# Two attention layers, gated linear recurrence, dilated attention and a feed-forward block

A Trainium2 kernel in raw Bass, and a series of changes to it. Each change is traced through the code, then its result is given.

`plan()` lays out one list, `STEPS`, of weight blocks, bank drains, norms, attention half-steps and recurrence parts, and the tensor, scalar and vector queues each walk that list in order. Dense products accumulate in PSUM banks 0 to 3 from a weight ring of four slots, while scores, transposes and attention outputs of diff, sb and fox use banks named by `S0`, `S1`, `BT` and `BO`. Attention is pipelined over units `n`: scores for unit `n`, transposes for `n - 1` and value products for `n - 2` share a step. Each bank has a `bank_full` and a `bank_free` semaphore, and `USE` records the counts that `full`, `drained` and `earlier` wait for. Further semaphores such as `s_pv_done`, `s_soft` and `s_rms` order the SBUF tiles between the engines.

## The inputs

The reference program's inputs, by name, type and shape:

~~~text
x: float32 [1, 512, 1024]
w_in: float32 [2, 1024, 6152]
forget_bias: float32 [2, 8]
diff_lambda: float32 [2, 4, 64]
diff_subln: float32 [2, 128]
w_out: float32 [2, 1536, 1024]
pre_norm: float32 [2, 1024]
post_norm: float32 [2, 1024]
positions_2: int32 [1, 512]
pre_mix_norm_2: float32 [1, 1024]
w_in_2: float32 [1, 1024, 8704]
conv_w_2: float32 [1, 4, 1024]
conv_b_2: float32 [1, 1024]
w_rg_2: float32 [1, 16, 64, 64]
b_rg_2: float32 [1, 1024]
w_ig_2: float32 [1, 16, 64, 64]
b_ig_2: float32 [1, 1024]
lru_lambda_2: float32 [1, 1024]
w_lru_proj_2: float32 [1, 1024, 1024]
w_attn_proj_2: float32 [1, 512, 1024]
w_out_2: float32 [1, 1024, 1024]
post_mix_norm_2: float32 [1, 1024]
pre_ffn_norm_2: float32 [1, 1024]
w_ffn_gate_2: float32 [1, 1024, 2816]
w_ffn_up_2: float32 [1, 1024, 2816]
w_ffn_down_2: float32 [1, 2816, 1024]
post_ffn_norm_2: float32 [1, 1024]
~~~

## The kernel

This version passes the check below. Parts that the changes do not touch are left out, as marked.

~~~python
import math
import numpy as np
import concourse.bass as bass
from concourse import mybir
S, D, P = 512, 1024, 128
TT, DC = S // P, D // P
DEPTH, HD = 2, 64
KINDS = ("diff", "sb", "fox")
ROT1, ROT2 = 16, 32
H2, G2 = 4, 3
D_FF = 2816
FC = D_FF // P
NEG = -1e30
EPS = 1e-6
BC = 2
COLS = 512
RING = 4
LAM_INIT = [0.8 - 0.6 * math.exp(-0.3 * l) for l in range(DEPTH)]
HEADS_AT = {"diff": (10, 13, 16, 18), "sb": (11, 13, 16, 18), "fox": (12, 14, 16, 18), "dil": (8, 13, 17, 18)}
ATT_STEPS = 19
NORM_CHUNKS = (range(DC // 2), range(DC // 2, DC))
S0, S1, BT, BO = 4, 5, 6, 7
MASKS = ("causal", "strict", "chunk", "prev", "mod4d", "mod4", "mod16d", "mod16")
def plan():
    groups, steps, blocks = [], [], []
    def dense(tag, rows, orient, **more):
        g = dict(tag=tag, n=rows // BC, orient=orient, index=len(groups), first=len(blocks), **more)
        groups.append(g)
        out = []
        for k in range(g["n"]):
            out.append(("block", len(blocks), len(groups) - 1, k, (0, 1, 2, 3)))
            blocks.append((len(groups) - 1, k))
        out.append(("drain", len(groups) - 1))
        return out
    def weave(segments, others):
        out, at = [], 0
        for dense_steps, upto in segments:
            rest = [half for st in dense_steps
                    for half in ([st[:4] + ((0, 1),), st[:4] + ((2, 3),)] if st[0] == "block" else [st])]
            n, seen = sum(st[0] == "block" for st in rest), 0
            for i, other in enumerate(others[at:upto]):
                while rest and (seen < math.ceil(n * (i + 1) / (upto - at)) or rest[0][0] != "block"):
                    seen += rest[0][0] == "block"
                    out.append(rest.pop(0))
                out.append(other)
            out += rest
            at = upto
        return out
    def tile_by_tile(dense_steps):
        *rest, one, two, drain = dense_steps
        return rest + [blk[:4] + ((j,),) for j in range(4) for blk in (one, two)] + [drain]
    def attention(l, kind):
        return [("att", l, kind, n, part) for n in range(ATT_STEPS) for part in range(2)]
    def project(tag, l, ki, m=0):
        turn = KINDS[ki] == "diff" and tag == "qk"
        out = dense(tag, DC, "tok" if turn or tag == "v" else "feat", l=l, kind=KINDS[ki], ki=ki, m=m)
        return out + ([("rope", len(groups) - 1)] if turn else [])
    def output(l, ki):
        return [st for m in range(2) for st in dense("o", 4, "tok", l=l, kind=KINDS[ki], ki=ki, m=m)]
    for l in range(DEPTH):
        steps.append(("norm", l))
        if l > 0:
            steps.append(("spill", l))
        steps += project("qk", l, 0, 0)
        steps.append(("forget", l))
        steps += project("qk", l, 0, 1) + project("v", l, 0)
        for ki, kind in enumerate(KINDS):
            more = ki + 1 < len(KINDS)
            done = 2 * HEADS_AT[kind][0]
            if ki == 0:
                parts = [(project("g", l, 0) + project("v", l, 1), done)]
            else:
                parts = [(output(l, ki - 1) + project("qk", l, ki, 1), 15), (project("g", l, ki), done)]
            ahead = project("qk", l, ki + 1, 0) if more else []
            parts.append((ahead + (project("v", l, 2) if ki == 1 else []), 2 * ATT_STEPS))
            steps += weave(parts, attention(l, kind))
        steps.append(("xback", l))
        steps += tile_by_tile(output(l, len(KINDS) - 1))
        steps.append(("post", l))
    steps.append(("norm", 2))
    steps.append(("spill", 2))
    steps += dense("xr", DC, "feat", m=0)
    lru = [("lru", part, c) for part in ("decide", "decay", "scale", "scan") for c in range(DC)]
    parts = [(dense("xr", DC, "feat", m=1), DC // 2), (dense("gr", DC, "feat", m=0, which=0), DC),
             (dense("gr", DC, "feat", m=1, which=0), 2 * DC), (dense("gate", DC, "feat", m=0, which=0), 3 * DC + 3),
             (dense("gate", DC, "feat", m=1, which=0), 3 * DC + 6)]
    first_mix = dense("mix", DC, "feat", m=0, which=0)
    steps += weave(parts + [(first_mix[:2], len(lru))], lru) + first_mix[2:]
    steps += dense("mix", DC, "feat", m=1, which=0)
    steps.append(("angles",))
    for g in range(G2):
        for tag in ("q2", "k2"):
# ... lines 93 to 121 left out
    maps = 0
    def take(key, bank, signal=True):
        use[key] = (bank, used[bank], full[bank] + 1 if signal else None)
        used[bank] += 1
        full[bank] += 1 if signal else 0
    marks, count = {}, {}
    def mark(name, key):
        count[name] = count.get(name, 0) + 1
        marks[name, key] = count[name]
# ... lines 131 to 187 left out
def unit_maps(kind):
    return range(3 if kind == "dil" else 2)
def value_maps(kind):
    return {"diff": range(1), "dil": range(3)}.get(kind, range(2))
STEPS, GROUPS, BLOCKS, USE, MARKS = plan()
NB = len(BLOCKS)
def build(nc, x, wstream, w_ff, f_bias, lam_vec, subln, gains, post_gains, masks, ident_in, sel_in, rope1, positions,
          inv_freq, conv_w, conv_b, w_gates, b_gates, lru_lambda, x_spill, out):
    f32, f32r, bf16, i32 = mybir.dt.float32, mybir.dt.float32r, mybir.dt.bfloat16, mybir.dt.int32
    ALU, ACT, AX = mybir.AluOpType, mybir.ActivationFunctionType, mybir.AxisListType
# ... lines 198 to 240 left out
    PAD = 4
# ... lines 242 to 278 left out
    bank = [nc.alloc_psum_tensor(f"bank{i}", [P, S], f32) for i in range(8)]
    s_high_done = nc.alloc_semaphore("high_done")
    s_low_done = nc.alloc_semaphore("low_done")
    s_block_used = nc.alloc_semaphore("block_used")
    s_consts = nc.alloc_semaphore("consts")
    s_first = nc.alloc_semaphore("first")
    s_dve_step = nc.alloc_semaphore("dve_step")
    s_act_step = nc.alloc_semaphore("act_step")
    s_rows_max = nc.alloc_semaphore("rows_max")
    s_sticks = nc.alloc_semaphore("sticks")
    s_qk_high = nc.alloc_semaphore("qk_high")
    s_v_high = nc.alloc_semaphore("v_high")
    s_p_high = nc.alloc_semaphore("p_high")
    s_soft = nc.alloc_semaphore("soft")
    s_pv_done = nc.alloc_semaphore("pv_done")
    s_rms = nc.alloc_semaphore("rms")
    s_y_high = nc.alloc_semaphore("y_high")
    s_y_low = nc.alloc_semaphore("y_low")
    x_in = [nc.alloc_semaphore(f"x_in{t}") for t in range(TT)]
    s_x_new = nc.alloc_semaphore("x_new")
    s_h_scale = nc.alloc_semaphore("h_scale")
    s_h_rows = nc.alloc_semaphore("h_rows")
    s_norm_high = nc.alloc_semaphore("norm_high")
    s_gain_in = nc.alloc_semaphore("gain_in")
    s_roped = nc.alloc_semaphore("roped")
    s_ff_split = nc.alloc_semaphore("ff_split")
    s_ff_log = nc.alloc_semaphore("ff_log")
    s_ck_ready = nc.alloc_semaphore("ck_ready")
    s_lam_dots = nc.alloc_semaphore("lam_dots")
    s_lam_exp = nc.alloc_semaphore("lam_exp")
    s_spilled = nc.alloc_semaphore("spilled")
    s_wg_in = nc.alloc_semaphore("wg_in")
    s_conv_done = nc.alloc_semaphore("conv_done")
    s_ix_done = nc.alloc_semaphore("ix_done")
    s_exp_done = nc.alloc_semaphore("exp_done")
    s_am_done = nc.alloc_semaphore("am_done")
    s_mult_done = nc.alloc_semaphore("mult_done")
    s_lru_val = nc.alloc_semaphore("lru_val")
    s_lru_high = nc.alloc_semaphore("lru_high")
    s_lru_low = nc.alloc_semaphore("lru_low")
    s_lam_log = nc.alloc_semaphore("lam_log")
    s_lam8_ready = nc.alloc_semaphore("lam8_ready")
    s_ang_ready = nc.alloc_semaphore("ang_ready")
    s_sin_done = nc.alloc_semaphore("sin_done")
    s_mix_high = nc.alloc_semaphore("mix_high")
    s_mix_low = nc.alloc_semaphore("mix_low")
    s_hid_val = nc.alloc_semaphore("hid_val")
    s_hid_high = nc.alloc_semaphore("hid_high")
    s_hid_low = nc.alloc_semaphore("hid_low")
    s_x_back = nc.alloc_semaphore("x_back")
    s_stored = nc.alloc_semaphore("stored")
    s_y_scale = nc.alloc_semaphore("y_scale")
    s_setup = nc.alloc_semaphore("setup")
    loaded = [nc.alloc_semaphore(f"loaded{i}") for i in range(RING)]
    bank_full = [nc.alloc_semaphore(f"bank_full{i}") for i in range(8)]
    bank_free = [nc.alloc_semaphore(f"bank_free{i}") for i in range(8)]
    def full(key):
        return bank_full[USE[key][0]], USE[key][2]
    def drained(key):
        return bank_free[USE[key][0]], USE[key][1] + 1
    def earlier(key):
        return bank_free[USE[key][0]], USE[key][1]
# ... lines 341 to 344 left out
    def bank_of(key):
        return bank[USE[key][0]]
    def freed(key):
        return bank_free[USE[key][0]]
    def filled(key):
        return bank_full[USE[key][0]]
    def group(tag, **m):
        return next(g for g in GROUPS if g["tag"] == tag and all(g.get(k) == v for k, v in m.items()))
    def group_drained(g):
        return [drained(("dense", g["index"], j)) for j in range(4)]
    def group_turned(g):
        return [drained(("rope", g["index"], j)) for j in range(4)]
    def geometry(kind, a, i):
        first = max(i - 1, 0) if kind == "dil" and a == 0 else 0
        return first, i + 1 - first
    def mask_of(kind, a, i, kb):
# ... lines 361 to 364 left out
        return {"diff": "chunk", "sb": "strict", "fox": "causal"}[kind] if kb == i else None
    def row_tile(kind, n):
        return n % 4 if kind == "dil" else 3 - n % 4
    def p_slot(kind, n, a):
        return (n % 2) * (3 if kind == "dil" else 2) + a
# ... lines 370 to 375 left out
    LAST = [group("o", l=l, ki=len(KINDS) - 1, m=1)["index"] for l in range(DEPTH)]
    LAST += [group("o2", m=1)["index"], group("down", m=1)["index"]]
    AFTER_NORM = {("qk", 0, 0, 0): 0, ("qk", 1, 0, 0): 1, ("xr", 0, 0, 0): 2, ("ffn", 0, 0, 0): 3}
# ... lines 379 to 399 left out
    def ready(pe, l, kind, m=0):
        if kind == "dil":
            for g in range(G2):
                for done_tile in group_turned(group("q2", g=g)):
                    pe.wait_ge(*done_tile)
                for done_tile in group_turned(group("k2", g=g)):
                    pe.wait_ge(*done_tile)
            return
        for done_tile in (group_turned if kind == "diff" else group_drained)(group("qk", l=l, kind=kind, m=m)):
            pe.wait_ge(*done_tile)
        if kind == "fox":
            pe.wait_ge(s_ck_ready, l + 1)
# ... lines 412 to 415 left out
    FIRST = [(ident, ident_in), (g_pre, gains)]
    CONSTS = [(mask_b, masks), (sel, sel_in), (wff, w_ff),
              (fb, f_bias), (lv, lam_vec), (sub_g, subln), (rope_1, rope1), (posi, positions),
              (invf, inv_freq), (cw, conv_w), (cb, conv_b), (bg, b_gates), (lam8[:, 0], lru_lambda)]
    def whole(t):
        return t if isinstance(t, bass.AP) else t[tuple(slice(None) for _ in t.shape)]
    with nc.Block() as block:
# ... lines 423 to 460 left out
        def _(pe):
# ... lines 462 to 470 left out
            def product(b, gi, k, tiles):
                g = GROUPS[gi]
                A, w = operand(g), w_hl[:, b % RING]
                if tiles[0] == 0:
# ... lines 475 to 477 left out
                    if g["tag"] == "mix":
                        if g["which"] == 0:
                            pe.wait_ge(s_lru_low, last)
                        else:
                            pe.wait_ge(*drained(("Y", 2, "dil", last - 1)))
                    if g["tag"] == "o2":
                        pe.wait_ge(s_mix_low, last)
                    if g["tag"] == "down":
                        pe.wait_ge(s_hid_low, last)
                if tiles[0] == 0 and (g["tag"], g.get("l", 0), g.get("ki", 0), g.get("m", 0)) in AFTER_NORM:
                    for c in range(k * BC, (k + 1) * BC):
                        pe.wait_ge(*drained(("norm", AFTER_NORM[g["tag"], g.get("l", 0), g.get("ki", 0), g.get("m", 0)], c)))
                if tiles[0] == 0:
                    pe.wait_ge(s_low_done, b + 1)
                for j in tiles:
# ... lines 493 to 496 left out
                    for cc in range(BC):
                        c, feat = k * BC + cc, g["orient"] == "feat"
                        ws, as_ = (js, slice(None)) if feat else (slice(None), js)
                        mm = three(bank[j][:, :], (w[:, 0, cc, ws], w[:, 1, cc, ws]),
                                   (A[:, c, 0, as_], A[:, c, 1, as_]), feat,
                                   start=(c == 0), stop=(c == g["n"] * BC - 1))
                    if k == g["n"] - 1 and j < 3:
                        mm.then_inc(filled(("dense", gi, j)), 1)
                if tiles[-1] == 3:
                    mm.then_inc(s_block_used, 1)
            def keep_busy(done, n):
                pe.wait_ge(*drained(done))
                for _ in range(n):
                    pe.matmul(bank[0][:, :], mask_b[:, len(MASKS), :], mask_b[:, 0:4, :].rearrange("p a n -> p (a n)"),
                              start=True, stop=True)
            def norm_turn(i, part):
                if i > 0 and part == 0:
                    keep_busy(("dense", LAST[i - 1], 0), 10)
                for c in NORM_CHUNKS[part]:
                    if earlier(("norm", i, c))[1] > 0:
                        pe.wait_ge(*earlier(("norm", i, c)))
                for t in range(TT):
                    if part == 0 and i > 0 and t > 0:
                        keep_busy(("dense", LAST[i - 1], 0), 5)
                    if part == 0:
                        pe.wait_ge(s_h_rows, i * TT + t + 1)
                    for c in NORM_CHUNKS[part]:
                        tr = pe.matmul(bank_of(("norm", i, c))[:, t * P:(t + 1) * P], x_res[:, t, c * P:(c + 1) * P],
                                       diag[:, t, :], start=True, stop=True)
                        if t == TT - 1:
                            tr.then_inc(filled(("norm", i, c)), 1)
                if i > 0 and part == 0:
                    keep_busy(("dense", LAST[i - 1], 0), 4)
            def forget(l):
                if earlier(("ff", l))[1] > 0:
                    pe.wait_ge(*earlier(("ff", l)))
                to = bank_of(("ff", l))
                pe.wait_ge(s_ff_split, l + 1)
                for c in range(DC):
                    mm = three(to[0:8, :], (wff_hl[:, 0, c], wff_hl[:, 1, c]), (act_hl[:, c, 0, :], act_hl[:, c, 1, :]),
                               True, start=(c == 0), stop=(c == DC - 1))
                mm.then_inc(filled(("ff", l)), 1)
            def rope_turn(gi, nth):
                pe.wait_ge(s_roped, nth)
                if nth == 1:
                    pe.wait_ge(s_first, 16 * len(FIRST))
                for j in range(4):
                    if earlier(("rope", gi, j))[1] > 0:
# ... lines 545 to 549 left out
            def scores(l, kind, n):
                p, i = n // 4, row_tile(kind, n)
                for a in unit_maps(kind):
                    first, nb = geometry(kind, a, i)
                    if earlier(("S", l, kind, n, a))[1] > 0:
                        pe.wait_ge(*earlier(("S", l, kind, n, a)))
                    to = bank_of(("S", l, kind, n, a))
                    rows, keys = slice(i * P, (i + 1) * P), slice(first * P, (first + nb) * P)
                    if kind == "dil":
                        pe.matmul(to[:, 0:nb * P], q2[:, a * H2 + p, rows], k2[:, a * H2 + p, keys], start=True, stop=False)
                    else:
                        pe.matmul(to[:, 0:nb * P], q_dup[:, p, a, rows], k_hl[:, p, a, keys], start=True, stop=False)
                        pe.matmul(to[:, 0:nb * P], q_low[:, p, a, rows], k_hl[:, p, a, keys], start=False, stop=False)
                    if kind == "fox":
                        pe.matmul(to[:, 0:nb * P], sel_r[:, 2 * p + a:2 * p + a + 1].broadcast_to([P, P]), ck[:, 0:nb * P],
                                  start=False, stop=False)
                    masked = [kb for kb in range(first, first + nb) if mask_of(kind, a, i, kb)]
                    for kb in masked:
                        cols = slice((kb - first) * P, (kb - first + 1) * P)
                        mm = pe.matmul(to[:, cols], mask_b[:, len(MASKS), :],
                                       mask_b[:, MASKS.index(mask_of(kind, a, i, kb)), :],
                                       start=False, stop=(kb == masked[-1]))
                    mm.then_inc(filled(("S", l, kind, n, a)), 1)
            def turn(l, kind, n, a):
                _, nb = geometry(kind, a, row_tile(kind, n))
                if earlier(("T", l, kind, n, a))[1] > 0:
                    pe.wait_ge(*earlier(("T", l, kind, n, a)))
                to = bank_of(("T", l, kind, n, a))
                pe.wait_ge(*drained(("S", l, kind, n, 1 if kind == "diff" else a)))
                for kb in range(nb):
                    tr = pe.transpose(to[:, kb * P:(kb + 1) * P],
                                      probs[:, p_slot(kind, n, a), kb * P:(kb + 1) * P], ident[:, :])
                tr.then_inc(filled(("T", l, kind, n, a)), 1)
            def values(l, kind, n):
                p, i = n // 4, row_tile(kind, n)
                if earlier(("O", l, kind, n))[1] > 0:
                    pe.wait_ge(*earlier(("O", l, kind, n)))
                to = bank_of(("O", l, kind, n))
                for a in value_maps(kind):
                    first, nb = geometry(kind, a, i)
                    pe.wait_ge(*drained(("T", l, kind, n, a)))
                    slot = USE["map", l, kind, n, a] % 3
                    for kb in range(nb):
                        keys = slice(kb * P, (kb + 1) * P)
                        if kind in ("sb", "fox"):
                            v, o = vhl[:, kb, 2 * p + a], to[:, a * P:(a + 1) * P]
                            pe.matmul(o, pt_hl[:, slot, 0, keys], v.rearrange("p h d -> p (h d)"),
                                      start=(kb == 0), stop=False)
                            mm = pe.matmul(o[:, HD:P], pt_hl[:, slot, 1, keys], v[:, 1, :],
                                           start=False, stop=(kb == nb - 1))
                            continue
                        v, at_ = (v2, (a * H2 + p) * P) if kind == "dil" else (vv, p * P)
                        mm = pe.matmul(to[:, 0:P], probs_t[:, slot, keys], v[:, first + kb, at_:at_ + P],
                                       start=(a == 0 and kb == 0),
                                       stop=(a == value_maps(kind)[-1] and kb == nb - 1))
                    mm.then_inc(s_pv_done, 1)
            def heads_turn(l, kind, p):
                if earlier(("Y", l, kind, p))[1] > 0:
                    pe.wait_ge(*earlier(("Y", l, kind, p)))
                to = bank_of(("Y", l, kind, p))
                pe.wait_ge(*drained(("O", l, kind, 4 * p + 3)))
                for i in range(TT):
                    tr = pe.transpose(to[:, i * P:(i + 1) * P], y_tok[:, p, i, :], ident[:, :])
# ... lines 613 to 624 left out
            for st in STEPS:
# ... lines 626 to 631 left out
                elif st[0] == "ropeturn":
                    ropes += 1
                    rope_turn(st[1], ropes)
                    if ropes == 1:
                        pe.wait_ge(s_consts, 16 * len(CONSTS))
                elif st[:2] == ("lru", "decide"):
                    gates(st[2])
                elif st[0] == "att":
                    _, l, kind, n, part = st
                    if part == 0:
                        if n == 0:
                            ready(pe, l, kind)
                        if n == 2:
                            values_ready(pe, l, kind)
                        if n == 8 and kind != "dil":
                            ready(pe, l, kind, 1)
                        if n < 16:
                            scores(l, kind, n)
                        if kind == "fox" and 13 <= n < 18:
                            keep_busy(("dense", group("g", l=l, kind=kind)["index"], 0), 4)
                        if 0 <= n - 1 < 16:
                            turn(l, kind, n - 1, 0)
                        if 0 <= n - 2 < 16:
                            values(l, kind, n - 2)
                    else:
                        if kind == "fox" and 13 <= n < 18:
                            keep_busy(("dense", group("g", l=l, kind=kind)["index"], 0), 4)
                        if 0 <= n - 1 < 16:
                            for a in value_maps(kind)[1:]:
                                turn(l, kind, n - 1, a)
                        if n in HEADS_AT[kind]:
                            heads_turn(l, kind, HEADS_AT[kind].index(n))
        @block.scalar
        def _(act):
            step = [0]
            def link(ins):
                step[0] += 1
                ins.then_inc(s_act_step, 1)
                act.wait_ge(s_act_step, step[0])
# ... lines 671 to 690 left out
            def norm(i):
                if i == 0:
                    act.preload_act_table_set("natural_log_exp_and_others")
                    act.wait_ge(s_setup, 1)
                    for t in range(TT):
                        norm_row(0, t)
                    act.wait_ge(s_first, 16 * len(FIRST))
                act.dma_start(g_post[:, :], post_gains[i:i + 1, :].partition_broadcast(P)).then_inc(s_gain_in, 16)
                if i > 0:
# ... lines 700 to 705 left out
            def forget(l):
                act.wait_ge(*drained(("ff", l)))
                link(nc.scalar.activation(ff_log, ff_in, ACT.Abs))
                link(nc.scalar.activation(ff_log, ff_log, ACT.Exp, scale=-1.0))
                nc.scalar.activation(ff_log, ff_log, ACT.Ln, bias=ones[0:8, 0:1]).then_inc(s_ff_log, 1)
                act.wait_ge(s_lam_dots, l + 1)
                nc.scalar.activation(lam[:, 2:4], lam[:, 0:2], ACT.Exp).then_inc(s_lam_exp, 1)
# ... lines 713 to 811 left out
            def turned(l, kind, n, a):
                _, nb = geometry(kind, a, row_tile(kind, n))
                m = USE["map", l, kind, n, a]
                act.wait_ge(*full(("T", l, kind, n, a)))
                if m > 2:
                    act.wait_ge(s_pv_done, m - 2)
                ps = bank_of(("T", l, kind, n, a))[:, 0:nb * P]
                if kind in ("sb", "fox"):
                    nc.scalar.activation(pt_hl[:, m % 3, 0, 0:nb * P], ps, ACT.Copy).then_inc(s_p_high, 1)
                    return
                nc.scalar.activation(probs_t[:, m % 3, 0:nb * P], ps, ACT.Copy).then_inc(freed(("T", l, kind, n, a)), 1)
            def row_rms(l, n):
                act.wait_ge(s_pv_done, USE["map", l, "diff", n, 0] + 1)
                link(nc.scalar.activation(y_sq[:, :], bank[BO][:, 0:P], ACT.Square, accum_out=stat[:, 16:17]))
                link(nc.scalar.activation(stat[:, 17:18], stat[:, 16:17], ACT.Ln, bias=eps[:, 0:1], scale=1.0 / P))
                nc.scalar.activation(stat[:, 18 + n % 2:19 + n % 2], stat[:, 17:18], ACT.Exp, scale=-0.5)\
                    .then_inc(s_rms, 1)
            def heads(l, kind, p):
# ... lines 830 to 833 left out
                else:
                    act.wait_ge(*drained(("Y", l, kind, p)))
                    src = y_tmp[:, :]
                if p == 0 and (l, kind) != (0, KINDS[0]):
                    act.wait_ge(s_block_used, o_end(l, kind))
                nc.scalar.activation(y_hl[:, p, 0, :], src, ACT.Copy).then_inc(s_y_high, 1)
            def lru(part, c):
# ... lines 841 to 853 left out
                elif part == "decay":
                    act.wait_ge(*drained(("r", c)))
                    if c == 0:
                        act.wait_ge(s_lam8_ready, 1)
# ... lines 858 to 867 left out
            def first_half(i):
# ... lines 869 to 872 left out
                for t in range(TT):
                    act.wait_ge(*drained(("dense", LAST[i] - 1, t)))
                    link(nc.scalar.activation(probs[:, 0, :], y[:, t, 0:D // 2], ACT.Square,
                                              accum_out=stat[:, 40 + t:41 + t]))
                link(nc.scalar.activation(stat[:, 44:48], stat[:, 40:44], ACT.Identity, bias=eps[:, 0:1], scale=1.0 / D))
            def post(i):
# ... lines 879 to 881 left out
                for t in range(TT):
                    act.wait_ge(*drained(("dense", LAST[i], t)))
                    row_scale(y, t, 20, stat[:, 44 + t:45 + t]).then_inc(s_y_scale, 1)
                    if i < 3 and t > 0:
# ... lines 886 to 888 left out
            for st in STEPS:
# ... lines 890 to 931 left out
                elif st[0] == "xback":
                    act.wait_ge(s_pv_done, USE["map", st[1], "fox", 15, 1] + 1)
                    src = x_spill if st[1] else x.rearrange("b (t p) d -> p (b t) d", p=P)
                    act.dma_start(x_res[:, :, :], src).then_inc(s_x_back, 16)
# ... lines 936 to 940 left out
                elif st[0] == "mixsplit":
                    for c in range(4 * st[1], 4 * st[1] + 4):
                        act.wait_ge(*drained(("dense", group("mix", m=st[1], which=1)["index"], c % 4)))
                        nc.scalar.activation(act_hl[:, c, 0, :], mix[:, c, :], ACT.Copy).then_inc(s_mix_high, 1)
                elif st[0] == "post":
                    post(st[1])
        @block.vector
        def _(dve):
            step = [0]
            def link(ins):
                step[0] += 1
                ins.then_inc(s_dve_step, 1)
                dve.wait_ge(s_dve_step, step[0])
# ... lines 954 to 960 left out
            def setup_constants():
                dve.wait_ge(s_consts, 16 * len(CONSTS))
                link(nc.vector.tensor_copy(sel_r[:, :], sel[:, :]))
                for l in range(DEPTH):
# ... lines 965 to 971 left out
            def norm(i):
                if i == 0:
                    dve.wait_ge(s_first, 16 * len(FIRST))
                    for t in range(TT):
                        norm_row(0, t)
# ... lines 977 to 990 left out
            def forget(l):
                dve.wait_ge(*full(("ff", l)))
                ps = bank_of(("ff", l))
                nc.vector.tensor_scalar(ff_in, ps[0:8, :], fb[0:8, l:l + 1], None, ALU.add).then_inc(freed(("ff", l)), 1)
                dve.wait_ge(s_lam_exp, l + 1)
                link(nc.vector.tensor_tensor(lam[:, 5:6], lam[:, 3:4], lam[:, 2:3], ALU.subtract))
                link(nc.vector.tensor_scalar(lam[:, 4:5], lam[:, 5:6], -LAM_INIT[l], None, ALU.add))
                dve.wait_ge(s_ff_log, l + 1)
                dve.wait_ge(*drained(("ff", l)))
                link(nc.vector.scalar_tensor_tensor(out=ff_in, in0=ff_in, scalar=0.0, in1=ff_log,
                                                    op0=ALU.min, op1=ALU.subtract))
                link(nc.vector.tensor_tensor_scan(ckf[0:8, :], ones[0:8, 0:1].broadcast_to([8, S]), ff_in,
                                                  0.0, ALU.mult, ALU.subtract))
                link(nc.vector.tensor_copy(ck[0:8, :], ckf[0:8, :]))
                nc.vector.tensor_tensor(ck[32:40, :], ckf[0:8, :], ck[0:8, :].bitcast(f32), ALU.subtract)\
                    .then_inc(s_ck_ready, 1)
                dve.wait_ge(s_ck_ready, l + 1)
            def drain(gi, tiles=range(4)):
# ... lines 1009 to 1023 left out
                for j in tiles:
# ... lines 1025 to 1029 left out
                    if tag == "o":
# ... lines 1031 to 1033 left out
                        else:
                            dve.wait_ge(*drained(("dense", group("o", l=g["l"], ki=g["ki"] - 1, m=g["m"])["index"], j)))
                            nc.vector.tensor_tensor(dst, ps[:, :], dst, ALU.add).then_inc(done, 1)
                    elif tag == "o2":
# ... lines 1038 to 1040 left out
                    elif tag == "mix":
                        gates = group("gate", m=g["m"], which=g["which"])["index"]
                        dve.wait_ge(*drained(("dense", gates, j)))
                        dst = mix[:, 4 * g["m"] + j, :]
                        if g["which"] == 0:
                            nc.vector.tensor_tensor(dst, ps[:, :], dst, ALU.mult).then_inc(done, 1)
                        else:
                            link(nc.vector.tensor_tensor(y_tmp[:, :], ps[:, :], sig[:, 4 * g["m"] + j, :], ALU.mult))
                            nc.vector.tensor_tensor(dst, dst, y_tmp[:, :], ALU.add).then_inc(done, 1)
                            dve.wait_ge(*drained(("dense", gi, j)))
                    elif tag == "ffn":
                        n = 2 * g["m"] + j - 2
                        dve.wait_ge(*drained(("dense", gi, j - 2)))
                        if n - 1 > 0:
                            dve.wait_ge(s_hid_low, n - 1)
# ... lines 1056 to 1061 left out
            def qk_low(g, j, key):
                p, heads_ = 2 * g["m"] + j // 2, (slice(0, HD), slice(HD, P))
                dve.wait_ge(s_qk_high, MARKS["qk_high", (g["index"], j)])
                ps = bank_of(key)
                for a, rows in enumerate(heads_):
# ... lines 1067 to 1078 left out
            def rope(gi, nth):
                g = GROUPS[gi]
                for t in range(TT):
                    dve.wait_ge(*drained(("dense", gi, t)))
                if g["tag"] in ("q2", "k2"):
                    dve.wait_ge(s_sin_done, 1)
# ... lines 1085 to 1099 left out
            def stick(l, kind, n, a):
                _, nb = geometry(kind, a, row_tile(kind, n))
                row = probs[:, p_slot(kind, n, a), 0:nb * P - 1]
                ps = bank_of(("S", l, kind, n, a))
                back = ps[:, 0:nb * P][:, ::-1]
                dve.wait_ge(s_sticks, MARKS["sticks", (l, kind, n, a)])
                link(nc.vector.tensor_tensor_scan(back, back, zero[:, 0:1].broadcast_to([P, nb * P]), 1.0, ALU.mult, ALU.add))
                nc.vector.tensor_tensor(row, ps[:, 1:nb * P], row, ALU.mult).then_inc(freed(("S", l, kind, n, a)), 1)
            def maxima(l, kind, n):
                par = n % 2
                for a in unit_maps(kind):
                    _, nb = geometry(kind, a, row_tile(kind, n))
                    dve.wait_ge(*full(("S", l, kind, n, a)))
                    ps = bank_of(("S", l, kind, n, a))
                    if kind == "dil":
                        link(nc.vector.tensor_reduce(stat[:, 32 + a:33 + a], ps[:, 0:nb * P], AX.X, ALU.max))
                    else:
                        nc.vector.tensor_reduce(nmax[:, par, a:a + 1], ps[:, 0:nb * P], AX.X, ALU.max, negate=True)\
                            .then_inc(s_rows_max, 1)
                if kind == "dil":
                    nc.vector.tensor_reduce(nmax[:, par, 0:1], stat[:, 32:35], AX.X, ALU.max, negate=True)\
                        .then_inc(s_rows_max, 1)
            def inverses(l, kind, n):
                par = n % 2
                if kind == "diff":
                    dve.wait_ge(*drained(("S", l, kind, n, 0)))
                    dve.wait_ge(s_soft, MARKS["soft", (l, kind, n, 1)])
                else:
                    for a in unit_maps(kind):
                        dve.wait_ge(*drained(("S", l, kind, n, a)))
                if kind == "dil":
                    link(nc.vector.tensor_reduce(stat[:, 36:37], sums[:, par, 0:3], AX.X, ALU.add))
                    link(nc.vector.reciprocal(rinv[:, n % 4, 0:1], stat[:, 36:37]))
                    return
                link(nc.vector.reciprocal(rinv[:, n % 4, 0:2], sums[:, par, 0:2]))
                if kind == "diff":
                    _, nb = geometry(kind, 0, row_tile(kind, n))
                    r0, r1 = probs[:, p_slot(kind, n, 0), 0:nb * P], bank_of(("S", l, kind, n, 1))[:, 0:nb * P]
                    link(nc.vector.tensor_tensor(rinv[:, n % 4, 1:2], rinv[:, n % 4, 1:2], lam[:, 4:5], ALU.mult))
                    link(nc.vector.tensor_scalar(r0, r0, rinv[:, n % 4, 0:1], None, ALU.mult))
                    nc.vector.scalar_tensor_tensor(out=r0, in0=r1, scalar=rinv[:, n % 4, 1:2], in1=r0,
                                                   op0=ALU.mult, op1=ALU.add).then_inc(freed(("S", l, kind, n, 1)), 1)
            def turned(l, kind, n, a):
                _, nb = geometry(kind, a, row_tile(kind, n))
                m = USE["map", l, kind, n, a]
                ps = bank_of(("T", l, kind, n, a))[:, 0:nb * P]
                done = freed(("T", l, kind, n, a))
                if kind in ("sb", "fox"):
                    dve.wait_ge(s_p_high, MARKS["p_high", (l, kind, n, a)])
                    nc.vector.tensor_tensor(pt_hl[:, m % 3, 1, 0:nb * P], ps, pt_hl[:, m % 3, 0, 0:nb * P].bitcast(f32),
                                            ALU.subtract).then_inc(done, 1)
                    return
                dve.wait_ge(*full(("T", l, kind, n, a)))
                if m > 2:
                    dve.wait_ge(s_pv_done, m - 2)
                nc.vector.tensor_copy(probs_t[:, m % 3, 0:nb * P], ps).then_inc(done, 1)
            def outputs(l, kind, n):
                p, i = n // 4, row_tile(kind, n)
                dve.wait_ge(s_pv_done, USE["map", l, kind, n, value_maps(kind)[-1]] + 1)
                dst = y_tok[:, p, i, :]
                o = bank[BO]
                done = freed(("O", l, kind, n))
                if kind == "diff":
                    dve.wait_ge(s_rms, MARKS["rms", (l, kind, n)])
                    nc.vector.tensor_scalar(dst, o[:, 0:P], stat[:, 18 + n % 2:19 + n % 2], None, ALU.mult).then_inc(done, 1)
                    return
                if kind == "dil":
                    nc.vector.tensor_scalar(dst, o[:, 0:P], rinv[:, n % 4, 0:1], None, ALU.mult).then_inc(done, 1)
                    return
                passes = o[:, 0:2 * P].rearrange("p (a h d) -> p a d h", a=2, h=2)
                heads_ = dst.rearrange("p (a d) -> p a d", a=2)
                if kind == "sb":
                    nc.vector.tensor_reduce(heads_, passes, AX.X, ALU.add).then_inc(done, 1)
                    return
                both = o[:, 2 * P:3 * P].rearrange("p (a d) -> p a d", a=2)
                link(nc.vector.tensor_reduce(both, passes, AX.X, ALU.add))
                nc.vector.tensor_tensor(heads_, both, rinv[:, n % 4, 0:2].unsqueeze(2).broadcast_to([P, 2, HD]), ALU.mult)\
                    .then_inc(done, 1)
            def heads(l, kind, p):
# ... lines 1179 to 1191 left out
                dve.wait_ge(s_y_high, MARKS["y_high", (l, kind, p)])
                dve.wait_ge(*drained(("Y", l, kind, p)))
                nc.vector.tensor_tensor(y_hl[:, p, 1, :], y_tmp[:, :], y_hl[:, p, 0, :].bitcast(f32), ALU.subtract)\
                    .then_inc(s_y_low, 1)
                dve.wait_ge(s_y_low, MARKS["y_low", (l, kind, p)])
            def convolve(c):
                if c % 4 == 0:
                    for done_tile in group_drained(group("xr", m=c // 4)):
                        dve.wait_ge(*done_tile)
                dst = xc[:, c, :]
                link(nc.vector.tensor_scalar(dst, xpad[:, c, 1:1 + S], cw[:, c, 0:1], cb[:, c:c + 1], ALU.mult, ALU.add))
                for j in range(1, 3):
                    link(nc.vector.scalar_tensor_tensor(out=dst, in0=xpad[:, c, 1 + j:1 + j + S], scalar=cw[:, c, j:j + 1],
                                                        in1=dst, op0=ALU.mult, op1=ALU.add))
                nc.vector.scalar_tensor_tensor(out=dst, in0=xpad[:, c, 4:4 + S], scalar=cw[:, c, 3:4], in1=dst,
                                               op0=ALU.mult, op1=ALU.add).then_inc(s_conv_done, 1)
# ... lines 1208 to 1211 left out
            def lru(part, c):
                if part == "decide":
                    if c == 0:
                        dve.wait_ge(s_lam_log, 1)
                        link(nc.vector.tensor_scalar(lam8[:, 2], lam8[:, 0], -1.0, 0.0, ALU.mult, ALU.max))
                        link(nc.vector.tensor_tensor(lam8[:, 2], lam8[:, 2], lam8[:, 1], ALU.add))
                        nc.vector.tensor_scalar(lam8[:, 2], lam8[:, 2], -8.0, None, ALU.mult).then_inc(s_lam8_ready, 1)
                        link(nc.vector.memset(xpad[:, :, 0:PAD], 0.0))
                        convolve(0)
                    if c == DC // 2:
                        convolve(c)
                    if c + 1 < DC and c + 1 != DC // 2:
                        convolve(c + 1)
                    dve.wait_ge(*drained(("i", c)))
                    nc.vector.tensor_tensor(xc[:, c, :], probs[:, 4 + c % 2, :], xc[:, c, :], ALU.mult).then_inc(s_ix_done, 1)
                elif part == "decay":
                    dve.wait_ge(s_exp_done, c + 1)
                    link(nc.vector.tensor_tensor(probs_t[:, 0, :], lru_am[:, c, 0, :], lru_am[:, c, 0, :], ALU.mult))
                    nc.vector.scalar_tensor_tensor(out=lru_am[:, c, 1, :], in0=probs_t[:, 0, :], scalar=1.0,
                                                   in1=lru_am[:, c, 1, :], op0=ALU.add, op1=ALU.mult).then_inc(s_am_done, 1)
                    dve.wait_ge(s_am_done, c + 1)
                elif part == "scan":
                    if c % 4 == 0:
                        for done_tile in group_drained(group("gr", m=c // 4)):
                            dve.wait_ge(*done_tile)
                    dve.wait_ge(s_mult_done, c + 1)
# ... lines 1238 to 1248 left out
            def angles():
# ... lines 1250 to 1266 left out
                PI = 3.1415925
# ... lines 1268 to 1287 left out
            for st in STEPS:
# ... lines 1289 to 1304 left out
                elif st[0] == "ropeturn":
                    rope_low(st[1])
                elif st[0] == "att":
                    _, l, kind, n, part = st
                    if part == 0:
                        if n < 16 and kind != "sb":
                            maxima(l, kind, n)
                        if kind in ("sb", "fox") and 0 <= n - 1 < 16:
                            turned(l, kind, n - 1, 0)
                        if n < 16 and kind == "diff":
                            inverses(l, kind, n)
                        if 0 <= n - 2 < 16:
                            outputs(l, kind, n - 2)
                        if n < 16 and kind == "sb":
                            for a in range(2):
                                stick(l, kind, n, a)
                    else:
                        if 0 <= n - 1 < 16 and kind != "diff":
                            turned(l, kind, n - 1, 1)
                        if n < 16 and kind in ("fox", "dil"):
                            inverses(l, kind, n)
                        if n in HEADS_AT[kind]:
                            heads(l, kind, HEADS_AT[kind].index(n))
                elif st[0] == "lru":
                    lru(*st[1:])
                elif st[0] == "angles":
                    angles()
                elif st[0] == "mixsplit":
                    for c in range(4 * st[1], 4 * st[1] + 4):
                        dve.wait_ge(s_mix_high, c + 1)
                        nc.vector.tensor_tensor(act_hl[:, c, 1, :], mix[:, c, :], act_hl[:, c, 0, :].bitcast(f32),
                                                ALU.subtract).then_inc(s_mix_low, 1)
                elif st[0] == "post":
                    post(st[1])
def kernel(**inputs):
# ... lines 1340 to 1422 left out
    for name, v in given.items():
        given[name] = v = np.ascontiguousarray(v)
        args[name] = nc.dram_tensor(name, v.shape, mybir.dt.from_np(v.dtype), kind="ExternalInput").ap()
    args["x_spill"] = nc.dram_tensor("x_spill", (P, TT, D), mybir.dt.float32, kind="Internal").ap()
    args["out"] = nc.dram_tensor("out", (1, S, D), mybir.dt.float32, kind="ExternalOutput").ap()
# ... lines 1428 to 1430 left out
~~~

## The check

Each version is built for the chip and then run in the instruction-level simulator with its race detector on. The run must end, and the outputs must be finite and agree with the reference within bounds. A version can fail by a data race (a PSUM bank conflict among them), a semaphore race, a deadlock, NaN or inf, wrong values, a read of memory that it has not written, or a refusal by the build. The simulator fills memory that was never written with NaN and refuses most reads of bytes that still belong to an earlier tile.

## Change 1, to the kernel above

~~~diff
--- before.py
+++ after.py
@@ -504,20 +504,11 @@
                         mm.then_inc(filled(("dense", gi, j)), 1)
                 if tiles[-1] == 3:
                     mm.then_inc(s_block_used, 1)
-            def keep_busy(done, n):
-                pe.wait_ge(*drained(done))
-                for _ in range(n):
-                    pe.matmul(bank[0][:, :], mask_b[:, len(MASKS), :], mask_b[:, 0:4, :].rearrange("p a n -> p (a n)"),
-                              start=True, stop=True)
             def norm_turn(i, part):
-                if i > 0 and part == 0:
-                    keep_busy(("dense", LAST[i - 1], 0), 10)
                 for c in NORM_CHUNKS[part]:
                     if earlier(("norm", i, c))[1] > 0:
                         pe.wait_ge(*earlier(("norm", i, c)))
                 for t in range(TT):
-                    if part == 0 and i > 0 and t > 0:
-                        keep_busy(("dense", LAST[i - 1], 0), 5)
                     if part == 0:
                         pe.wait_ge(s_h_rows, i * TT + t + 1)
                     for c in NORM_CHUNKS[part]:
@@ -525,8 +516,6 @@
                                        diag[:, t, :], start=True, stop=True)
                         if t == TT - 1:
                             tr.then_inc(filled(("norm", i, c)), 1)
-                if i > 0 and part == 0:
-                    keep_busy(("dense", LAST[i - 1], 0), 4)
             def forget(l):
                 if earlier(("ff", l))[1] > 0:
                     pe.wait_ge(*earlier(("ff", l)))
@@ -647,15 +636,11 @@
                             ready(pe, l, kind, 1)
                         if n < 16:
                             scores(l, kind, n)
-                        if kind == "fox" and 13 <= n < 18:
-                            keep_busy(("dense", group("g", l=l, kind=kind)["index"], 0), 4)
                         if 0 <= n - 1 < 16:
                             turn(l, kind, n - 1, 0)
                         if 0 <= n - 2 < 16:
                             values(l, kind, n - 2)
                     else:
-                        if kind == "fox" and 13 <= n < 18:
-                            keep_busy(("dense", group("g", l=l, kind=kind)["index"], 0), 4)
                         if 0 <= n - 1 < 16:
                             for a in value_maps(kind)[1:]:
                                 turn(l, kind, n - 1, a)
@@ -1311,13 +1296,13 @@
                             maxima(l, kind, n)
                         if kind in ("sb", "fox") and 0 <= n - 1 < 16:
                             turned(l, kind, n - 1, 0)
-                        if n < 16 and kind == "diff":
-                            inverses(l, kind, n)
                         if 0 <= n - 2 < 16:
                             outputs(l, kind, n - 2)
                         if n < 16 and kind == "sb":
                             for a in range(2):
                                 stick(l, kind, n, a)
+                        if n < 16 and kind == "diff":
+                            inverses(l, kind, n)
                     else:
                         if 0 <= n - 1 < 16 and kind != "diff":
                             turned(l, kind, n - 1, 1)
~~~

The change removes `keep_busy` and all its filler matmuls into `bank[0]`, and places the diff `inverses` call after `outputs` on the vector queue. Two things are to be checked: whether every remaining tensor-engine instruction still has the waits it needs without those on `drained(done)`, and whether `outputs(l, kind, n - 2)` can finish its waits on `s_pv_done` and `s_rms` before `inverses(l, kind, n)` has run.

Each `keep_busy` call was a wait on `drained(done)` for tile 0 of one dense group, then matmuls into `bank[0]` without a `then_inc`, so they raised no semaphore. The instructions that stood behind them have waits of their own. `norm_turn` awaits `earlier(("norm", i, c))` and `s_h_rows`; `turn` awaits `earlier` for its T bank and `drained(("S", ...))`; `values` awaits `earlier` for its O bank and `drained(("T", ...))`; `heads_turn` awaits `earlier` for its Y bank and `drained(("O", ...))`. None of these reads dense tile 0. The next product in `bank[0]` opens with `start=(c == 0)`, so it used nothing that a filler left. The first place holds.

`outputs(l, kind, n - 2)` needs `values(n - 2)` and `row_rms`. On the tensor queue `values(n - 2)` follows `scores(n)`, whose `earlier` counts only bank uses planned before it, and `turn(n - 1, 0)`, which needs `inverses(n - 1)`, one vector step back. `values` itself needs `outputs(n - 3)` for its bank, and `row_rms` waits on `s_pv_done`. No link is `inverses(n)`. For diff, `outputs` reads `bank[BO]` and `stat` and writes `y_tok`; `inverses` writes `rinv` and `probs`, so the order leaves the values alone.

Verdict: it passes the check.

Result: the version passed the check.

## Change 2, to the kernel above

~~~diff
--- before.py
+++ after.py
@@ -507,8 +507,7 @@
             def keep_busy(done, n):
                 pe.wait_ge(*drained(done))
                 for _ in range(n):
-                    pe.matmul(bank[0][:, :], mask_b[:, len(MASKS), :], mask_b[:, 0:4, :].rearrange("p a n -> p (a n)"),
-                              start=True, stop=True)
+                    pe.matmul(bank[0][:, :], act_hl[:, 0, 0, 0:P], act_hl[:, 0, 0, :], start=True, stop=True)
             def norm_turn(i, part):
                 if i > 0 and part == 0:
                     keep_busy(("dense", LAST[i - 1], 0), 10)
~~~

The filler matmuls in `keep_busy` now take both operands from `act_hl[:, 0, 0]` instead of `mask_b`, still writing `bank[0]`. Two things are to be checked: whether no engine writes `act_hl[:, 0, 0, :]` unordered with the fillers of `norm_turn`, including those after `filled(("norm", i, c))` is signalled, and whether `act_hl[:, 0, 0, :]` is written and stable during the fox-step fillers.

A filler now reads `act_hl[:, 0, 0, :]`, the chunk that the norm refills: `product` awaits `drained(("norm", ...))` for chunk `c` before reading its operand, and `forget` multiplies by `act_hl[:, c, 0, :]`. The tensor engine releases the refill of chunk 0 with `filled(("norm", i, 0))`. In `norm_turn(1, 0)` that increment is on chunk 0's matmul at `t == 3`. The 10 leading fillers and the three batches of 5 precede it, and the Trainium skill (TensorE: Matmul & The Clock Gate) states that matmuls complete in program order. Behind it come the matmuls of chunks 1 to 3 and then `keep_busy(("dense", LAST[i - 1], 0), 4)`. Those four reads lie past the signal, so the write of chunk 0 is not ordered after them.

The fox fillers are ordered: the layer's `qk` blocks awaited all eight norm drains earlier on this queue, and the next norm's signals come later. A chip would not be harmed, since the filler product is never read and the next `product` replaces it with `start=(c == 0)`. The check still counts the unordered write as a race.

Verdict: it fails with a data race.

Result: the version failed with a data race.

~~~text
RaceCondition: Single-core race (core 0)
WRITE(act_hl_51) without proper synchronization with prior op READ(act_hl_51) which is PE instruction #2541, but this WRITE is only synchronized with PE instructions through #2534.
Prior Instruction I-3405 :  PE Matmult out=[dt.float32@bank0_set:[[512, 128], [1, 512]]] in=[dt.float32r@act_hl_51_set:[[8192, 128], [1, 512]], dt.float32r@act_hl_51_set:[[8192, 128], [1, 128]]] start_tensor_calc=True stop_tensor_calc=True tile_size=(128, 128) tile_position=(0, 0) 
Current Instruction I-12572 : ACT Activation wait:S[bank_full4]>=54 out=[dt.float32r@act_hl_51_set:[[8192, 128], [1, 512]]] in=[dt.float32@bank4_set:[[512, 128], [1, 512]], 0, dt.float32@g_pre_88_set+8:[[32, 128], [1, 1]], 0] func=ActivationFunctionType.Copy  update:S[norm_high]++1
~~~

## Change 3, to the kernel above

~~~diff
--- before.py
+++ after.py
@@ -19,6 +19,7 @@
 HEADS_AT = {"diff": (10, 13, 16, 18), "sb": (11, 13, 16, 18), "fox": (12, 14, 16, 18), "dil": (8, 13, 17, 18)}
 ATT_STEPS = 19
 NORM_CHUNKS = (range(DC // 2), range(DC // 2, DC))
+LRU_EARLY = 7
 S0, S1, BT, BO = 4, 5, 6, 7
 MASKS = ("causal", "strict", "chunk", "prev", "mod4d", "mod4", "mod16d", "mod16")
 def plan():
@@ -71,9 +72,10 @@
                 parts = [(project("g", l, 0) + project("v", l, 1), done)]
             else:
                 parts = [(output(l, ki - 1) + project("qk", l, ki, 1), 15), (project("g", l, ki), done)]
-            ahead = project("qk", l, ki + 1, 0) if more else []
-            parts.append((ahead + (project("v", l, 2) if ki == 1 else []), 2 * ATT_STEPS))
+            parts.append((project("qk", l, ki + 1, 0) if more else [], 2 * ATT_STEPS))
             steps += weave(parts, attention(l, kind))
+            if ki == 1:
+                steps += project("v", l, 2)
         steps.append(("xback", l))
         steps += tile_by_tile(output(l, len(KINDS) - 1))
         steps.append(("post", l))
@@ -1218,9 +1220,7 @@
                         nc.vector.tensor_scalar(lam8[:, 2], lam8[:, 2], -8.0, None, ALU.mult).then_inc(s_lam8_ready, 1)
                         link(nc.vector.memset(xpad[:, :, 0:PAD], 0.0))
                         convolve(0)
-                    if c == DC // 2:
-                        convolve(c)
-                    if c + 1 < DC and c + 1 != DC // 2:
+                    if c + 1 < DC:
                         convolve(c + 1)
                     dve.wait_ge(*drained(("i", c)))
                     nc.vector.tensor_tensor(xc[:, c, :], probs[:, 4 + c % 2, :], xc[:, c, :], ALU.mult).then_inc(s_ix_done, 1)
@@ -1311,13 +1311,13 @@
                             maxima(l, kind, n)
                         if kind in ("sb", "fox") and 0 <= n - 1 < 16:
                             turned(l, kind, n - 1, 0)
-                        if n < 16 and kind == "diff":
-                            inverses(l, kind, n)
                         if 0 <= n - 2 < 16:
                             outputs(l, kind, n - 2)
                         if n < 16 and kind == "sb":
                             for a in range(2):
                                 stick(l, kind, n, a)
+                        if n < 16 and kind == "diff":
+                            inverses(l, kind, n)
                     else:
                         if 0 <= n - 1 < 16 and kind != "diff":
                             turned(l, kind, n - 1, 1)
~~~

The change moves the fox `v` projection behind the sb attention, calls `convolve(4)` at `c == 3`, places diff `inverses` after `outputs`, and adds an unused constant. Two things are to be checked: whether the moved `v` blocks and drain fall between the sb and fox uses of `vhl` on every queue, and whether the `xr` `m=1` drains that `convolve(4)` awaits can complete before `decide` 3 finishes.

`project("v", l, 2)` yields four blocks (`DC // BC`) and a drain, appended after `weave` has emitted all 38 sb half-steps. All three queues run `for st in STEPS`, so each meets the group between sb step 18 and fox step 0. The last sb read of `vhl` is `values(l, "sb", 15)` at `n == 17`. The Trainium skill (TensorE: Matmul & The Clock Gate) states that matmuls complete in program order, so the banks holding the new `v` are filled after that read. Fox reads `vhl` from `n == 2`, behind `values_ready`, and the drain precedes every fox step, so it awaits none of them. The slot is safe on both sides.

The `xr` `m=1` group is 4 blocks, cut into 8 halves, woven over `decide` 0 to 3. Two halves go before each, and once `seen` is 8 the drain is popped because `rest[0][0] != "block"`; only then is `decide` 3 appended. The drains awaited by `convolve(4)` therefore stand ahead of `decide` 3 on every queue. For diff, `outputs` uses `stat`, `bank[BO]` and `y_tok`, and `inverses` writes `rinv` and `probs`, so their order carries no data; `outputs(n - 2)` waits on `values(n - 2)`, which stands behind `turn(n - 1, 0)` and so needs `inverses(n - 1)`, not `inverses(n)`.

Verdict: it passes the check.

Result: the version passed the check.

## Change 4, on top of change 3

~~~diff
--- before.py
+++ after.py
@@ -1220,7 +1220,9 @@
                         nc.vector.tensor_scalar(lam8[:, 2], lam8[:, 2], -8.0, None, ALU.mult).then_inc(s_lam8_ready, 1)
                         link(nc.vector.memset(xpad[:, :, 0:PAD], 0.0))
                         convolve(0)
-                    if c + 1 < DC:
+                    if c == DC // 2:
+                        convolve(c)
+                    if c + 1 < DC and c + 1 != DC // 2:
                         convolve(c + 1)
                     dve.wait_ge(*drained(("i", c)))
                     nc.vector.tensor_tensor(xc[:, c, :], probs[:, 4 + c % 2, :], xc[:, c, :], ALU.mult).then_inc(s_ix_done, 1)
@@ -1311,13 +1313,13 @@
                             maxima(l, kind, n)
                         if kind in ("sb", "fox") and 0 <= n - 1 < 16:
                             turned(l, kind, n - 1, 0)
+                        if n < 16 and kind == "diff":
+                            inverses(l, kind, n)
                         if 0 <= n - 2 < 16:
                             outputs(l, kind, n - 2)
                         if n < 16 and kind == "sb":
                             for a in range(2):
                                 stick(l, kind, n, a)
-                        if n < 16 and kind == "diff":
-                            inverses(l, kind, n)
                     else:
                         if 0 <= n - 1 < 16 and kind != "diff":
                             turned(l, kind, n - 1, 1)
~~~

The change calls `convolve(4)` at the start of `decide` 4 instead of during `decide` 3, and places the diff `inverses` call before `outputs` again. Two things are to be checked: whether `convolve` runs once per chunk, in order, and before the vector queue waits on `drained(("i", c))`, and whether `inverses(l, kind, n)` can meet its `s_soft` wait before `outputs(l, kind, n - 2)` frees `bank[BO]`.

With `DC // 2` equal to 4, `decide` 0 calls `convolve(0)` and `convolve(1)`, `decide` 1 calls 2 and `decide` 2 calls 3. `decide` 3 calls none, since `c + 1 != DC // 2` is false. `decide` 4 calls 4 and then 5, `decide` 5 calls 6, `decide` 6 calls 7. Each chunk is computed once, in order, and `s_conv_done` has its increment for chunk `c` issued before `dve.wait_ge(*drained(("i", c)))`. `convolve(4)` awaits the `xr` `m=1` drains, which `weave` places ahead of `decide` 3. The first place holds.

`inverses(l, kind, n)` waits for unit `n`'s softmax, fed by `scores(n)` and by `maxima(n)`, the vector call just ahead. `scores(n)` is issued before `values(n - 2)` in its step; behind it in the past lies `values(n - 3)`, whose `earlier(("O", ...))` needs `outputs(n - 4)`. Even `row_rms(n - 2)` on the scalar queue waits on `s_pv_done` from `values(n - 2)`, which awaits `outputs(n - 3)`, run one vector step back. The release of `bank[BO]` by `outputs(n - 2)` is awaited by `values(n - 1)`, in tensor step `n + 1`. No circle closes.

Verdict: it passes the check.

Result: the version passed the check.

## Change 5, on top of change 1

~~~diff
--- before.py
+++ after.py
@@ -1139,7 +1139,7 @@
                     dve.wait_ge(s_pv_done, m - 2)
                 nc.vector.tensor_copy(probs_t[:, m % 3, 0:nb * P], ps).then_inc(done, 1)
             def outputs(l, kind, n):
-                p, i = n // 4, row_tile(kind, n)
+                p, i = n // 4, n % 4
                 dve.wait_ge(s_pv_done, USE["map", l, kind, n, value_maps(kind)[-1]] + 1)
                 dst = y_tok[:, p, i, :]
                 o = bank[BO]
@@ -1203,9 +1203,7 @@
                         nc.vector.tensor_scalar(lam8[:, 2], lam8[:, 2], -8.0, None, ALU.mult).then_inc(s_lam8_ready, 1)
                         link(nc.vector.memset(xpad[:, :, 0:PAD], 0.0))
                         convolve(0)
-                    if c == DC // 2:
-                        convolve(c)
-                    if c + 1 < DC and c + 1 != DC // 2:
+                    if c + 1 < DC:
                         convolve(c + 1)
                     dve.wait_ge(*drained(("i", c)))
                     nc.vector.tensor_tensor(xc[:, c, :], probs[:, 4 + c % 2, :], xc[:, c, :], ALU.mult).then_inc(s_ix_done, 1)
@@ -1296,13 +1294,13 @@
                             maxima(l, kind, n)
                         if kind in ("sb", "fox") and 0 <= n - 1 < 16:
                             turned(l, kind, n - 1, 0)
+                        if n < 16 and kind == "diff":
+                            inverses(l, kind, n)
                         if 0 <= n - 2 < 16:
                             outputs(l, kind, n - 2)
                         if n < 16 and kind == "sb":
                             for a in range(2):
                                 stick(l, kind, n, a)
-                        if n < 16 and kind == "diff":
-                            inverses(l, kind, n)
                     else:
                         if 0 <= n - 1 < 16 and kind != "diff":
                             turned(l, kind, n - 1, 1)
~~~

The change makes `outputs` index its row tile by `n % 4`, calls `convolve(4)` during `decide` 3, and places diff `inverses` before `outputs`. Two things are to be checked: whether the `y_tok[:, p, i, :]` slot written for unit `n` is that of the query rows `scores` used, for every kind, and whether the `xr` `m=1` drains awaited by `convolve(4)` can complete before `decide` 3 finishes.

`row_tile` gives `n % 4` for dil but `3 - n % 4` for diff, sb and fox. `scores` takes its query rows from it: at diff `n == 0` these are tile 3, tokens 384 to 511, and `values` sums that tile's four key blocks. `outputs` now stores the result in `y_tok[:, p, 0, :]`. Over `n = 4p` to `4p + 3`, tiles 3, 2, 1, 0 land in slots 0, 1, 2, 3. `heads_turn` transposes `y_tok[:, p, i, :]` into columns `i * P`, so tokens 0 to 127 carry the attention of tokens 384 to 511, and tiles 1 and 2 are exchanged as well. Only dil stays right. Every slot is still written once per `p` and `done` is raised as many times, so no wait stalls and the numbers stay finite but belong to other tokens.

The second place is sound. `weave` spreads the 8 halves of `xr` `m=1` two at a time before `decide` 0 to 3 and pops the drain before appending `decide` 3, so `convolve(4)` there finds its drains already ahead of it. The position of `inverses` touches no `y_tok` slot. The outputs of both layers are wrong through the reversed tiles.

Verdict: it gives wrong values.

Result: the version gave wrong values.

~~~text
output 0 (1, 512, 1024): relative error 1.323e+00 (under 2e-2 is asked for); farthest at (0, 87, 274): -99.19329071044922 for 250.92320251464844
~~~

## Change 6, to the kernel above

~~~diff
--- before.py
+++ after.py
@@ -1218,9 +1218,7 @@
                         nc.vector.tensor_scalar(lam8[:, 2], lam8[:, 2], -8.0, None, ALU.mult).then_inc(s_lam8_ready, 1)
                         link(nc.vector.memset(xpad[:, :, 0:PAD], 0.0))
                         convolve(0)
-                    if c == DC // 2:
-                        convolve(c)
-                    if c + 1 < DC and c + 1 != DC // 2:
+                    if c + 1 < DC:
                         convolve(c + 1)
                     dve.wait_ge(*drained(("i", c)))
                     nc.vector.tensor_tensor(xc[:, c, :], probs[:, 4 + c % 2, :], xc[:, c, :], ALU.mult).then_inc(s_ix_done, 1)
@@ -1311,13 +1309,13 @@
                             maxima(l, kind, n)
                         if kind in ("sb", "fox") and 0 <= n - 1 < 16:
                             turned(l, kind, n - 1, 0)
-                        if n < 16 and kind == "diff":
-                            inverses(l, kind, n)
                         if 0 <= n - 2 < 16:
                             outputs(l, kind, n - 2)
                         if n < 16 and kind == "sb":
                             for a in range(2):
                                 stick(l, kind, n, a)
+                        if n < 16 and kind == "diff":
+                            inverses(l, kind, n)
                     else:
                         if 0 <= n - 1 < 16 and kind != "diff":
                             turned(l, kind, n - 1, 1)
~~~

The change calls `convolve(4)` during `decide` 3 instead of at the start of `decide` 4, and places the diff `inverses` call after `outputs`. Two things are to be checked: whether the `xr` `m=1` drains awaited by `convolve(4)` can complete before `decide` 3 finishes, and whether `outputs(l, kind, n - 2)` can finish its waits on `s_pv_done` and `s_rms` before `inverses(l, kind, n)` has run.

The first segment of the recurrence weave is `(dense("xr", DC, "feat", m=1), DC // 2)`: 4 blocks, 8 halves, spread over `decide` 0 to 3. At `i` = 0, 1, 2, 3 the loop raises `seen` to 2, 4, 6, 8; at 8 the remaining drain satisfies `rest[0][0] != "block"` and is emitted, and `decide` 3 is appended after it. Every queue has thus passed the `xr` products and drain before its own `decide` 3 step, and nothing in them waits for that step. `convolve` runs 0 and 1 in `decide` 0, then one chunk per step up to 7 in `decide` 6, so `s_conv_done` counts the chunks in order.

`outputs(l, kind, n - 2)` awaits `s_pv_done` from `values(n - 2)`. That call needs `drained(("T", ...))` of unit `n - 2`, which goes back to `inverses(n - 2)`, and `bank[BO]` from `outputs(n - 3)`. Ahead of it on the tensor queue, `turn(n - 1, 0)` needs `inverses(n - 1)`, run in the previous vector step, and `scores(n)` needs banks from earlier units. `row_rms` raises `s_rms` after the same `s_pv_done`. `inverses(n)` is in none of these chains, so both waits end.

Verdict: it passes the check.

Result: the version passed the check.

## Change 7, on top of change 1

~~~diff
--- before.py
+++ after.py
@@ -560,7 +560,7 @@
                                        start=False, stop=(kb == masked[-1]))
                     mm.then_inc(filled(("S", l, kind, n, a)), 1)
             def turn(l, kind, n, a):
-                _, nb = geometry(kind, a, row_tile(kind, n))
+                _, nb = geometry(kind, a, n % 4)
                 if earlier(("T", l, kind, n, a))[1] > 0:
                     pe.wait_ge(*earlier(("T", l, kind, n, a)))
                 to = bank_of(("T", l, kind, n, a))
@@ -570,7 +570,7 @@
                                       probs[:, p_slot(kind, n, a), kb * P:(kb + 1) * P], ident[:, :])
                 tr.then_inc(filled(("T", l, kind, n, a)), 1)
             def values(l, kind, n):
-                p, i = n // 4, row_tile(kind, n)
+                p, i = n // 4, n % 4
                 if earlier(("O", l, kind, n))[1] > 0:
                     pe.wait_ge(*earlier(("O", l, kind, n)))
                 to = bank_of(("O", l, kind, n))
@@ -1296,13 +1296,13 @@
                             maxima(l, kind, n)
                         if kind in ("sb", "fox") and 0 <= n - 1 < 16:
                             turned(l, kind, n - 1, 0)
+                        if n < 16 and kind == "diff":
+                            inverses(l, kind, n)
                         if 0 <= n - 2 < 16:
                             outputs(l, kind, n - 2)
                         if n < 16 and kind == "sb":
                             for a in range(2):
                                 stick(l, kind, n, a)
-                        if n < 16 and kind == "diff":
-                            inverses(l, kind, n)
                     else:
                         if 0 <= n - 1 < 16 and kind != "diff":
                             turned(l, kind, n - 1, 1)
~~~

The change makes `turn` and `values` derive their geometry from `n % 4` instead of `row_tile(kind, n)`, and places diff `inverses` before `outputs`. Two things are to be checked: whether the key blocks these functions process match those `scores` and both `turned` functions handle for each kind, and whether `inverses(l, kind, n)` can meet its `s_soft` wait before `outputs(l, kind, n - 2)` frees `bank[BO]`.

For diff `geometry` yields `nb = i + 1`. `scores`, `maxima`, `inverses` and both `turned` use `3 - n % 4`, so units 0, 1, 2, 3 hold 4, 3, 2, 1 key blocks, while `turn` and `values` now take 1, 2, 3, 4. The rows sit in `probs` slot `(n % 2) * 2`. Units 0 and 1 transpose too few blocks, which gives a wrong sum but reads no unwritten column of `probs`. Unit 2 reads columns 256:384 of slot 0, left by unit 0's four blocks. Unit 3 is in slot 2, where unit 1 filled three blocks and unit 3 one, but the `qk` drains wrote all its columns before through `tok_tmp`, a view of `probs[:, 0:4, :]`. `values(0, "diff", 2)` runs `kb` to 2 and reads columns 256:384 of `probs_t[:, 2]`, a slot of `probs` where `turned` wrote only two blocks and nothing wrote before. This read falls in tensor step `n == 4` of the first attention, well ahead of any comparison.

The `inverses` position is sound: its `s_soft` mark follows `scores(n)` and `maxima(n)`, and the tensor queue reaches `scores(n)` before `values(n - 2)`. The release of `bank[BO]` by `outputs(n - 2)` is needed by `values(n - 1)`, a step later. The unwritten block of `probs` that `values` reads through `probs_t` decides.

Verdict: it reads memory that it has not written, or goes out of bounds.

Result: the version read memory that it had not written, or went out of bounds.

~~~text
RuntimeError: Attempt to read data for sbuf tensor probs_55 (id: 12) accessed memory that's uninitialized
~~~
